# A change to a kernel

A Trainium2 kernel in raw Bass. Each change is traced through the code before it is run; then its result is given, and at the end why.

## The inputs

From the reference program:

~~~python
D_MODEL = 1024
BATCH = 1
SEQ = 512
DEPTH = 1
HEAD_DIM = 64
NSA_HEADS = 8
NSA_KV_HEADS = 2
NSA_GROUP = NSA_HEADS // NSA_KV_HEADS
CMP_BLOCK = 32
CMP_STRIDE = 16
CMP_HIDDEN = 256
SLC_BLOCK = 64
N_SELECT = 16
WINDOW = 512
NSA_Q_BLOCK = 64
N_BRANCH = 3
CONV_CHANNELS = 256
CONV_WIDTH = 31
GLA_HEADS = 4
GLA_KEY_DIM = 128
GLA_VALUE_DIM = 256
GLA_GATE_RANK = 16
GLA_TAU = 16.0
GLA_CHUNK = 64
REL_BUCKETS = 32
REL_MAX_DIST = 128
D_FF = -(-8 * D_MODEL // (3 * 256)) * 256
PLE_DIM = 256
EPS = 1e-6
NEG = -1e30
BIG = 1e30
D_MIX = NSA_HEADS * HEAD_DIM + CONV_CHANNELS + GLA_VALUE_DIM
IN_SPLITS = (
    NSA_HEADS * HEAD_DIM,
    NSA_KV_HEADS * HEAD_DIM, NSA_KV_HEADS * HEAD_DIM,
    NSA_KV_HEADS * HEAD_DIM, NSA_KV_HEADS * HEAD_DIM,
    NSA_KV_HEADS * HEAD_DIM, NSA_KV_HEADS * HEAD_DIM,
    NSA_HEADS * N_BRANCH,
    2 * CONV_CHANNELS,
    GLA_KEY_DIM, GLA_KEY_DIM, GLA_VALUE_DIM,
    GLA_GATE_RANK,
    GLA_VALUE_DIM,
)
D_IN = sum(IN_SPLITS)
def setup_inputs(seed=0):
    out = dict(first_inputs(seed))
    for name, value in second_inputs(seed + 1).items():
        if name != "x":
            out[name + "_2"] = value
    return out
def setup_inputs(seed=0):
    import zlib
    import numpy as np
    out = dict(_drawn_inputs(seed))
    spreads = {}
    factors = {'cmp_pos_k': 24.436,
     'cmp_b1_k': 64.0,
     'cmp_pos_v': 3.146,
     'cmp_b1_v': 8.0,
     'conv_b': 5.1,
     'conv_ln_g': 3.04,
     'conv_ln_b': 8.0,
     'gla_b_alpha': 8.0,
     'gla_norm_g': 3.86,
     'ple_norm_g': 6.85,
     'ctx_2': 3.646,
     'c_ctx_2': 5.158,
     'norm1_g_2': 3.135,
     'norm2_g_2': 15.519,
     'decay_w2_2': 46.031,
     'iclr_a2_2': 7.875,
     'k_k_2': 200.0,
     'k_a_2': 5.39,
     'gn_g_2': 64.0,
     'gn_b_2': 200.0,
     'fourier_g_2': 40.168,
     'ffn_conv_b_2': 38.456}
    for name, (base, spread) in spreads.items():
        noise = np.random.default_rng([zlib.crc32(name.encode()), seed]).standard_normal(out[name].shape)
        drawn = base * np.exp(spread * noise) if base else spread * noise
        out[name] = jnp.asarray(drawn.astype(out[name].dtype))
    for name, factor in factors.items():
        out[name] = (out[name] * factor).astype(out[name].dtype)
    return out
~~~

## The kernel

This version passes the check below. Parts that the changes do not touch are left out, as marked.

~~~python
import math
from contextlib import ExitStack, contextmanager
import numpy as np
import concourse.bass as bass
from concourse import mybir
F32 = mybir.dt.float32
ALU = mybir.AluOpType
ACT = mybir.ActivationFunctionType
AX = mybir.AxisListType
P = 128
D = 1024
KT = D // P
S = 512
CTX = 256
T2 = CTX + S
EPS = 1e-6
NEG = -1e30
NPAIR = 4
QT = S // P
NCMP = S // 16 - 1
CONV_W = 31
FT = 2816 // P
# ... lines 23 to 30 stand in the diff
    NUNITS += _c
NUNITS_PAD = -(-NUNITS // 4) * 4
COLS = [("mix_g", 8), ("ffn_g", 8), ("ple_g", 8), ("fin_g", 8), ("b1k", 2), ("b1v", 2),
        ("posk", 16), ("posv", 16), ("conv_b", 2), ("ln_g", 2), ("ln_b", 2), ("conv_w", 2 * CONV_W),
        ("gla_b", 1), ("gla_g", 2), ("n1_g", 8), ("n2_g", 8), ("fin2_g", 8), ("ada_b", 48),
        ("c", 16), ("rconv", 36), ("w0", 8), ("a0", 8), ("k_k", 4), ("k_a", 4), ("r_k", 4),
# ... lines 37 to 42 left out
class Steps:
    def __init__(self, eng, sem):
        self.eng, self.sem, self.total, self.index, self.per = eng, sem, 0, None, 0
    def did(self, ins):
        ins.then_inc(self.sem, 1)
        self.total += 1
    def wait(self, engine=None):
# ... lines 50 to 55 left out
    def link(self, ins):
        self.did(ins)
        self.wait()
# ... lines 59 to 66 left out
    def __init__(self, sem, tag, orders, alone=()):
        self.sem_of, self.first, self.given = {}, {}, {}
        for engine, order in orders.items():
# ... lines 70 to 88 left out
def build(nc, A, out, upto=99, dump=None, nunits=NUNITS_PAD):
    with ExitStack() as ctx:
        sem_of = {}
        def sem(name):
            if name not in sem_of:
                sem_of[name] = ctx.enter_context(nc.semaphore(name))
            return sem_of[name]
        SB_COLS = 53000
        mem = ctx.enter_context(nc.sbuf_tensor("mem", [P, SB_COLS], F32))
        psum = ctx.enter_context(nc.psum_tensor("psum", [P, 8, 512], F32))
        ps = [psum[:, b, :] for b in range(8)]
# ... lines 100 to 120 left out
        ones = base.take(P)
        ones64 = base.take(P)
        cols = base.take(NCOLS)
        xT = base.take(KT, S)
        hT = base.take(KT, T2)
        sqr = base.take(KT, S)
        mod = base.take(48, 2)
        gains = base.take(3, KT)
        omka = base.take(4)
        rstd = base.take(512)
# ... lines 131 to 133 left out
        def col(name, i=0, n=1):
            return cols[:, COL0[name] + i:COL0[name] + i + n]
# ... lines 136 to 196 left out
        ctxT = r_ada.take(KT, CTX)
        rstdc = r_ada.take(CTX)
        rstdc2 = r_ada.take(CTX)
        units = A["units"]
        units_done = sem("units_done")
# ... lines 202 to 233 left out
        def per_unit(pe, u0, count, use, body=4):
            def one(j, i):
                slot = (u0 + j) % 4
                pe.wait_ge(landed[slot], 16 * ((u0 + j) // 4 + 1 + i * (body // 4)))
                use(slot, j, i).then_inc(units_done, 1)
            looped = 0
            if count // body > 1:
                looped = count // body * body
                with pe.Fori(0, count // body) as i:
                    for j in range(body):
                        one(j, i)
            for j in range(looped, count):
                one(j, 0)
        def product(pe, slot, rhs, dst, ready=None):
            for k in range(8):
                if ready:
                    ready(pe, k)
                last = pe.matmul(dst, ring[:, slot, k, :], rhs(k), start=(k == 0), stop=(k == 7))
            return last
        def linear_pe(pe, u0, count, rhs, bank_free, banks=4, ready=None):
            def use(slot, j, i):
                pe.wait_ge(bank_free, 4 * i + j + 1)
                return product(pe, slot, rhs, ps[j % banks], ready)
            per_unit(pe, u0, count, use)
# ... lines 258 to 264 stand in the diff
            norms[1] += KT * (shift is not None)
            pooled = pooled and source is not None
            sums = norms[3] = norms[3] + pooled
            def act(eng, steps):
                if r:
                    eng.wait_ge(summed, r)
                else:
                    eng.wait_ge(sem("eps_set"), 1)
# ... lines 273 to 278 stand in the diff
                eng.wait_ge(summed, r + 1)
                steps.link(eng.activation(rstd2[:, 0:n], ps[7][:, 0:n], ACT.Ln, scale=1.0 / D, bias=eps))
                eng.activation(rstd[:, 0:n], rstd2[:, 0:n], ACT.Exp, scale=-0.5).then_inc(rooted, 1)
                if late_rows:
                    late_rows(eng)
                if shift is not None:
                    for k in range(KT):
                        eng.wait_ge(scaled, KT * r + k + 1)
                        eng.activation(dst(k), dst(k), ACT.Identity, bias=shift(k)).then_inc(shifted, 1)
            def pool(eng, steps):
                for k in range(1, KT - 1):
                    eng.wait_ge(squared, KT * r + k + 1)
                    steps.link(eng.tensor_tensor(sqr[:, 0, 0:n], sqr[:, 0, 0:n], sqr[:, k, 0:n], ALU.add))
                eng.sem_inc(added, 1)
            def pe(eng, steps):
                if before_sum:
                    before_sum(eng)
                if pooled:
                    eng.wait_ge(added, sums)
                    eng.matmul(ps[7][:, 0:n], ones, sqr[:, 0, 0:n], start=True, stop=False)
                    eng.wait_ge(squared, KT * r + KT)
                    last = eng.matmul(ps[7][:, 0:n], ones, sqr[:, KT - 1, 0:n], start=False, stop=True)
                else:
                    for k in range(KT):
                        eng.wait_ge(squared, KT * r + k + 1)
                        last = eng.matmul(ps[7][:, 0:n], ones, sqr[:, k, 0:n], start=(k == 0), stop=(k == KT - 1))
                last.then_inc(summed, 1)
                if after_sum:
                    after_sum(eng)
            def dve(eng, steps):
                eng.wait_ge(rooted, r + 1)
                for k in range(KT):
                    eng.scalar_tensor_tensor(dst(k), src(k), g(k), rstd[:, 0:n], ALU.mult,
                                             ALU.mult).then_inc(scaled, 1)
# ... lines 313 to 318 stand in the diff
            def ready(eng, k):
                eng.wait_ge(s, n + k + 1)
            return ready
        x_in = [sem(f"x_in{k}") for k in range(KT)]
        first_loads = []
        @stage
        def start():
            def act(eng, steps):
                for k in (1, 3):
                    eng.dma_start(xT[:, k, :], A["xT"][:, k, :]).then_inc(x_in[k], 16)
                load(eng, "consts", mem[:, ident.offset:ident.offset + 3 * P], A["consts"])
                for k in (5, 7):
                    eng.dma_start(xT[:, k, :], A["xT"][:, k, :]).then_inc(x_in[k], 16)
                load(eng, "start", cols, A["cols"])
                load(eng, "start", onehot[0:32, :], A["onehot"])
                load(eng, "start", relb[0:32, :], A["rel_bias"])
                load(eng, "start", negmask[0:8, :], A["negmask"])
                load(eng, "start", gl_wa[0:16, :], A["gla_wa"])
                load(eng, "start", gl_mask, A["gl_mask"])
                eng.wait_ge(sem("eps_set"), 1)
                eng.activation(rstd2[:, 0:1], eps, ACT.Ln)
# ... lines 340 to 356 left out
        def norm1():
            return norm(lambda k: xT[:, k, :], lambda k: hT[:, k, 0:S], lambda k: col("mix_g", k),
                        source=lambda eng, k: eng.wait_ge(x_in[k], 16), pooled=False)
# ... lines 360 to 370 left out
        def front():
            free, swap, blocked, cleared = sem("in1_free"), sem("cmp_swap"), sem("cmp_blocked"), sem("cmp_cleared")
            u0 = UNIT0["in1"]
            ready = normed()
# ... lines 375 to 379 left out
            def pe(eng, steps):
# ... lines 381 to 383 left out
                def unit(name):
                    def use(slot, j, i):
                        bank_free(name)
                        return product(eng, slot, lambda k: hT[:, k, 0:S], bank(name), ready)
                    per_unit(eng, u0 + UNITS.index(name), 1, use)
# ... lines 389 to 602 left out
            def dve(eng, steps):
# ... lines 604 to 627 left out
                def taps():
# ... lines 629 to 634 left out
                    for k in range(CONV_W):
                        for m in range(2):
# ... lines 637 to 640 left out
                            tap = lambda: eng.scalar_tensor_tensor(cva[:, m, :], cvh[:, m, k:k + S], w, cva[:, m, :],
# ... lines 642 to 648 left out
                def states():
# ... lines 650 to 657 left out
                    for n in range(1, NCH - 1):
                        ins = eng.scalar_tensor_tensor(gl_st[:, n + 1, :], gl_st[:, n, :], gl_dn[:, n:n + 1], gl_st[:, n + 1, :],
# ... lines 660 to 722 left out
        def attention():
# ... lines 724 to 738 left out
            def pe(eng, steps):
                keys = [zT[:, ZKS, :], zT[:, ZKW, :]]
                def scores(u):
# ... lines 742 to 745 left out
                    for jj in range(NPAIR) if j is None else [j]:
                        for g in range(2):
                            r = slice(64 * g, 64 * g + 64)
                            at = 32 * jj if j is None else 0
# ... lines 750 to 753 left out
                def turn(u):
# ... lines 755 to 758 left out
                    for g in range(2):
                        for kb in range(1 if j is None else i + 1):
                            src = sc_c[:, 4 * g:4 * g + 4].rearrange("p j n -> p (j n)") if j is None else \
# ... lines 762 to 764 left out
                def weigh(u):
# ... lines 766 to 773 left out
                    for g in range(2):
# ... lines 775 to 777 left out
                        else:
                            at = 66 * (2 * b + g)
# ... lines 780 to 799 left out
            def dve(eng, steps):
                def maxima(u):
                    i, j, b = order[u]
                    n = nkeys(u)
                    at = 415 - 128 * i
# ... lines 805 to 881 left out
                    if u >= 4 and order[u - 4][2] == 1:
                        keep_out(*order[u - 4][:2])
                    if u < NU:
                        exponential(u)
            return dict(pe=pe, dve=dve, act=act, pool=pool)
# ... lines 887 to 894 stand in the diff
            load(eng, "ctxT", ctxT, A["ctxT"])
            eng.activation(cs[:, :, 0:2], view(col("c"), 0, [[1, 8], [8, 2]]), ACT.Silu).then_inc(cond, 1)
            eng.sem_inc(got, 2)
        def ctx_squares(eng):
            arrived(eng, "ctxT")
            for k in range(KT):
                eng.activation(sqc[:, k, :], ctxT[:, k, :], ACT.Square).then_inc(ctx_squared, 1)
# ... lines 902 to 906 left out
        def ada_units(eng, n, count):
            def use(slot, b, q):
                if q == 0 and b < 11:
                    eng.wait_ge(got, b + 1)
                for k in range(2):
                    for c in range(4):
                        last = eng.matmul(ps[ada_bank(b)][32 * c:32 * c + 32, 0:P], cs[:, 2 * q + k, :],
                                          ring[:, slot, 4 * k + c, :], start=(q == 0 and k == 0), stop=(q == 3 and k == 1))
                return last
            for j in range(n, n + count):
                per_unit(eng, ada_unit(j), 1, lambda slot, _, i: use(slot, j // 4, j % 4))
        def ada_turn(eng, first, last_, banks):
            eng.wait_ge(got, last_ + 3)
            for b in range(first, last_ + 1):
                n = b - first
                last = eng.transpose(ps[banks[n // 4]][:, P * (n % 4):P * (n % 4) + P], modrow[:, b, :], ident)
            last.then_inc(turned_, 1)
        def ada_row(eng, b):
            eng.wait_ge(units_done, ada_unit(4 * b + 3) + 1)
            eng.copy(modrow[:, b, :], ps[ada_bank(b)][:, 0:P]).then_inc(got, 1)
        def ada_columns(eng, steps, turn, lo, hi, banks, gained):
            eng.wait_ge(turned_, turn)
            for n, at in enumerate(range(lo, hi, 16)):
                to = min(at + 16, hi)
                steps.did(eng.tensor_tensor(mod[:, at:to, :].rearrange("p (b c) v -> p b c v", c=4),
                                            view(ps[banks[n]], 0, [[P, (to - at) // 4], [32, 4], [1, 2]]),
                                            view(col("ada_b", at), 0, [[4, (to - at) // 4], [1, 4], [0, 2]]), ALU.add))
            steps.wait()
            for n, at, v, g in gained:
                eng.scalar_tensor_tensor(gains[:, n, :], mod[:, at:at + 8, v], 1.0, col(g, 0, 8), ALU.add, ALU.mult)
# ... lines 937 to 943 stand in the diff
            def pe(eng, steps):
                def use(slot, j, i):
                    m, part = (j, 0) if per == 1 else (j // 2, j % 2) if j < 8 else (j - 8, 2)
                    if part == 0:
                        eng.wait_ge(free, r + 4 * i + m + 1)
                    for k in range(8 * part, min(8 * part + 8, ktiles)):
                        if ready:
                            ready(eng, k)
# ... lines 952 to 963 stand in the diff
                        x = xT[:, 4 * i + m, :]
                        if gate is None:
                            ins = eng.tensor_tensor(x, x, ps[m], ALU.add)
                        else:
                            ins = eng.scalar_tensor_tensor(x, ps[m], gate(4 * i + m), x, ALU.mult, ALU.add)
                        ins.then_inc(free, 1)
            return dict(pe=pe, dve=dve)
        def added():
            s, n = sem("residual_free"), 12 * (residuals[0] - 1) + 4
            def source(eng, k):
                eng.wait_ge(s, n + k + 1)
            return source
        @stage
# ... lines 977 to 1032 stand in the diff
        r3 = r2.remainder()
        pT = r3.take(2, S)
        pj = r3.take(KT, S)
        gt = r3.take(4, S)
        @joined
        def ple_project():
            free = sem("pp_free")
            u0 = UNIT0["pleproj"]
            def pe(eng, steps):
# ... lines 1042 to 1044 left out
                def use(slot, j, i):
                    for m in range(4):
                        eng.wait_ge(free, 4 * j + m + 1)
                        for k in range(2):
                            last = eng.matmul(ps[4 + m], ring[:, slot, 2 * m + k, :], pT[:, k, :], start=(k == 0),
                                              stop=(k == 1))
                    return last
                per_unit(eng, u0, 2, use)
            def act(eng, steps):
                load(eng, "pT", pT, A["pT"])
                eng.sem_inc(free, 4)
                for j in range(2):
                    eng.wait_ge(units_done, u0 + j + 1)
                    for m in range(4):
                        eng.copy(pj[:, 4 * j + m, :], ps[4 + m]).then_inc(free, 1)
            return dict(pe=pe, act=act)
        @joined
        def down1():
            multiplied = sem("f1_multiplied")
# ... lines 1064 to 1070 stand in the diff
        rstd_fin2 = actT[:, 9, :]
        epsones = actT[:, 10, 0:P]
        eps2 = actT[:, 10, P:P + 1]
        @joined
# ... lines 1075 to 1160 stand in the diff
                    eng.wait_ge(squared, 2 * m + 2)
# ... lines 1162 to 1175 stand in the diff
                                             ALU.mult).then_inc(scaled, 1)
                eng.wait_ge(fin_rooted, 1)
# ... lines 1178 to 1184 stand in the diff
        kC = r4.take(12, 4, C)
        vC = r4.take(12, 4, C)
        kkC = r4.take(12, 4, C)
        yC = r4.take(NCH, 4, C)
        fT = r4.take(4, S)
        gdT = r4.take(S)
# ... lines 1191 to 1195 left out
        sig = [r6.take(12, 4, C) for _ in range(2)]
# ... lines 1197 to 1203 left out
        mixed = Region(r7.end - 4096, r7.end).take(4, 2, S)
# ... lines 1205 to 1215 left out
        def project2():
            free, free_ctx, tapped = sem("in2_free"), sem("in2_free_ctx"), sem("in2_tapped")
            scaled_, squared, summed, varied, rooted = (sem("kk_" + x) for x in (
                "scaled", "squared", "summed", "varied", "rooted"))
            u0 = UNIT0["in2"]
            ready = normed()
# ... lines 1222 to 1228 left out
            def pieces(m):
                q, hp = m // 4, m % 4
                dst = (rC, kC, vC)[q]
# ... lines 1232 to 1236 left out
            def pe(eng, steps):
                def use(m):
                    def f(slot, j, i):
                        eng.wait_ge(free, m + 1)
                        last = product(eng, slot, lambda k: hT[:, k, CTX:T2], ps[m % 4], ready)
                        if m in both:
                            eng.wait_ge(free_ctx, m - 3)
                            last = product(eng, slot, lambda k: hT[:, k, 0:CTX], ps[4 + m % 4][:, 0:CTX],
                                           lambda eng, k: eng.wait_ge(ctx_shifted, k + 1))
                        return last
                    return f
                def key_sums(hp):
                    eng.wait_ge(squared, hp + 1)
                    if hp >= 2:
                        eng.wait_ge(varied, hp - 1)
                    b = 4 + 2 * (hp % 2)
                    eng.matmul(ps[b], ones64, ksq[:, hp % 2, 0:512], start=True, stop=True)
# ... lines 1254 to 1259 stand in the diff
                            key_sums(hp)
            def act(eng, steps):
                taps = [0]
                def first_taps(m):
                    eng.wait_ge(free, m + 5)
                    eng.wait_ge(free_ctx, max(m - 3, 0) + 4)
                    for dst, src, n in pieces(m):
                        eng.activation(dst, view(src, 0, [[C, n], [1, C]]), ACT.Copy, scale=col("rconv", m)).then_inc(tapped, 1)
                def key_squares(hp):
                    eng.wait_ge(scaled_, hp + 1)
                    if hp >= 2:
                        eng.wait_ge(summed, hp - 1)
                        eng.wait_ge(varied, hp + 1 - 2)
                    eng.activation(ksq[:, hp % 2, :].rearrange("p (c t) -> p c t", c=12), kkC[:, :, hp, :], ACT.Square)\
                       .then_inc(squared, 1)
                def key_roots(hp):
                    eng.wait_ge(varied, hp + 1)
                    eng.activation(kroot[:, hp % 2, :], kroot[:, hp % 2, :], ACT.Sqrt).then_inc(rooted, 1)
                for m in range(19):
                    eng.wait_ge(units_done, u0 + m + 1)
                    eng.copy(dest(m)[0], ps[m % 4]).then_inc(free, 1)
                    if m == 1:
                        eng.wait_ge(ctx_shifted, 8)
                        eng.wait_ge(sem("fin_put"), KT)
# ... lines 1284 to 1294 left out
                        key_roots(0)
                        key_roots(1)
                        key_squares(2)
                        key_squares(3)
                key_roots(2)
# ... lines 1300 to 1305 stand in the diff
                eng.sem_inc(free_ctx, 4)
                n_ = 0
                for m in range(14):
                    if m in both:
                        eng.wait_ge(units_done, u0 + m + 1)
                        eng.tensor_copy(dest(m)[1], ps[4 + m % 4][:, 0:CTX]).then_inc(free_ctx, 1)
                    for dst, src, n in pieces(m - 1) if 1 <= m <= 12 else ():
# ... lines 1313 to 1317 left out
                for hp in range(4):
                    eng.tensor_scalar(kkC[:, :, hp, :], kC[:, :, hp, :], col("k_k", hp), None, ALU.mult).then_inc(scaled_, 1)
                eng.wait_ge(scaled_, 4)
                for hp0 in (0, 2):
                    for hp in (hp0, hp0 + 1):
                        b = 4 + 2 * (hp % 2)
                        eng.wait_ge(summed, hp + 1)
# ... lines 1325 to 1343 left out
            def act(eng, steps):
                eng.wait_ge(*e("first", 1))
                eng.activation(lw, lowT[:, 0:T2], ACT.Tanh)
                eng.copy(la, lowT[:, T2:2 * T2]).then_inc(sem("low_moved"), 1)
                for n in range(16):
                    ct, tt = n // 4, n % 4
                    eng.wait_ge(*e("first", n + 1))
                    for q in range(2):
                        last = eng.copy(mixed[:, tt, q, ct * P:(ct + 1) * P], ps[n % 4][:, q * P:(q + 1) * P])
                    last.then_inc(e.of("firsts"), 1)
                for ct in range(4):
                    eng.wait_ge(*e("second", ct + 1))
                    eng.activation(sqr[:, 4 + ct, :], ps[4 + ct], ACT.Square).then_inc(e.of("squared"), 1)
                eng.wait_ge(*e("varied", 1))
                eng.activation(rstd2, rstd, ACT.Sqrt).then_inc(e.of("rooted"), 1)
# ... lines 1359 to 1390 left out
        def low_rank():
            made, read, rated, used = (sem("lr_" + x) for x in ("made", "read", "rated", "used"))
# ... lines 1393 to 1438 left out
                        steps.link(eng.tensor_scalar(a, a, col("k_a", hp), omka[:, hp:hp + 1], ALU.mult, ALU.add))
# ... lines 1440 to 1472 left out
        def rwkv():
# ... lines 1474 to 1498 left out
            def place(at, width=P):
                pair, slot = at
# ... lines 1501 to 1511 left out
            def dst(at, hp, r, lo=0, width=C, per=C):
                pair, slot = at
                lo += slot * P + (hp % 2) * per
                return psum[r, 2 * pair + hp // 2, lo:lo + width]
# ... lines 1516 to 1863 left out
                def added(c):
                    eng.tensor_tensor(sig[0][:, c], sig[0][:, c], sig[1][:, c], ALU.add)
# ... lines 1866 to 1916 left out
            def act(eng, steps):
                load(eng, "x_back", xT.rearrange("p a b -> p (a b)"), x_dram)
                load(eng, "g2w", g2w, A["g2w"])
                eng.activation(gsig, gdT, ACT.Sigmoid).then_inc(e.of("gate"), 1)
                for hp in range(4):
                    eng.wait_ge(*e("centred", hp + 1))
                    eng.activation(gsq[:, hp, :], gcen[:, hp, :], ACT.Square).then_inc(e.of("squared"), 1)
                for hp in range(4):
                    eng.wait_ge(*e("summed", hp + 1))
                    eng.activation(groot[hp], ps[4 + hp], ACT.Ln, scale=1.0 / 64, bias=eps_rw).then_inc(e.of("logged"), 1)
                eng.wait_ge(*e("logged", 4))
                for hp in range(4):
                    eng.activation(groot[hp], groot[hp], ACT.Exp, scale=-0.5).then_inc(e.of("rooted"), 1)
# ... lines 1930 to 1970 left out
        def out2():
            s, n = rw_ready[0]
            def ready(eng, k):
                if k >= 4:
                    eng.wait_ge(s, n + k - 3)
            return residual("out2", lambda k: fT[:, k, :] if k < 4 else rwT[:, k - 4, :], gate=lambda m: mod[:, 16 + m, 0:1],
                            ready=ready, primed=True)
        @joined
        def norm_ffn2():
            return norm(lambda k: xT[:, k, :], lambda k: hT[:, k, 0:S], lambda k: gains[:, 2, k:k + 1], source=added(),
                        rows=lambda eng: eng.sem_inc(sem("f2_free"), 4),
# ... lines 1982 to 1990 left out
        def ffn2():
            free, padded, convolved, silued, conv_used, used = (sem("f2_" + x) for x in (
                "free", "padded", "convolved", "silued", "conv_used", "used"))
            u0 = UNIT0["ffn2"]
            NI = FT // 2
            ready = normed()
# ... lines 1997 to 2019 left out
            def dve(eng, steps):
                def taps(i, f):
                    for j in (2 * f, 2 * f + 1):
                        eng.wait_ge(padded, 4 * i + j + 1)
                    for tap in range(9):
                        for j in (2 * f, 2 * f + 1):
                            w = fcw[:, tap, bass.ds(2 * i + f + FT * (j % 2), 1)]
                            src = pad[:, j, tap // 3:tap // 3 + 8, tap % 3:tap % 3 + 64]
# ... lines 2028 to 2059 left out
        def down2():
            used = sem("f2_used")
            def ready(eng, k):
# ... lines 2063 to 2065 left out
            return residual("down2", lambda k: act2T[:, k, :], ktiles=FT, gate=lambda m: mod[:, 40 + m, 0:1], ready=ready,
                            primed=True)
# ... lines 2068 to 2072 left out
        def _(eng):
            run(eng, "pe", Steps(eng, sem("pe_steps")))
        @block.vector
        def _(eng):
            run(eng, "dve", Steps(eng, sem("dve_steps")))
        @block.scalar
        def _(eng):
            run(eng, "act", Steps(eng, sem("act_steps")))
        @block.gpsimd
        def _(eng):
            run(eng, "pool", Steps(eng, sem("pool_steps")))
        @block.sync
        def _(eng):
# ... lines 2086 to 2093 left out
            if out is not None:
                scaled, n0 = norms[2]
# ... lines 2096 to 2120 left out
def layout(x):
    g = {k: np.asarray(v, np.float32) for k, v in x.items()}
    A = {}
# ... lines 2124 to 2129 left out
    units = {}
# ... lines 2131 to 2133 left out
    units["out1"] = _tiles(wo)
    def pairs(a, b):
        return np.stack([_tiles(a), _tiles(b)], axis=1).reshape(-1, P, 8, P)
    units["ffn1"] = pairs(g["ffn_w_gate"][0], g["ffn_w_up"][0])
    units["down1"] = _thirds_last(_tiles(g["ffn_w_down"][0]))
    pp = g["ple_w_proj"][0].reshape(2, P, 2, 4, P).transpose(2, 1, 3, 0, 4).reshape(2, P, 8, P)
# ... lines 2140 to 2152 stand in the diff
    units["ffn2"] = pairs(g["ffn_w_up_2"][0][:, :2816], g["ffn_w_up_2"][0][:, 2816:])
    units["down2"] = _thirds_last(_tiles(g["ffn_w_down_2"][0]))
    units = np.concatenate([units[name] for name, _ in STREAM])
    A["units"] = np.concatenate([units, np.zeros((NUNITS_PAD - len(units), P, 8, P), np.float32)])
    assert len(units) == NUNITS
    A["wn"] = np.concatenate([vs, vw, gv], axis=1).reshape(8, P, 512).transpose(1, 0, 2)
# ... lines 2159 to 2180 left out
    before, upto = s < t, s <= t
# ... lines 2182 to 2206 left out
def kernel(**inputs):
# ... lines 2208 to 2211 left out
    A = {k[3:]: nc.dram_tensor(k, v.shape, F32, kind="ExternalInput").ap() for k, v in arrays.items()}
# ... lines 2213 to 2216 left out
~~~

## The check

Each version is built for the chip and then run in the instruction-level simulator with its race detector on. The run must end, and the outputs must be finite and agree with the reference within bounds. A version can fail by a data race, a semaphore race, a deadlock, NaN or inf, wrong values, a read of memory that it has not written, or a refusal by the build. The simulator fills memory that was never written with NaN and refuses most reads of bytes that still belong to an earlier tile.

## Change 1, to the kernel above

~~~diff
--- before.py
+++ after.py
@@ -23,8 +23,8 @@
 C = 64
 NCH = S // C
 TOEP = 639
-STREAM = [("in1", 17), ("out1", 8), ("ada", 8), ("ffn1", 2 * FT + 20), ("pleproj", 2), ("down1", 24),
-          ("ada7", 4), ("ple", 16), ("ada10", 4), ("ada11", 4), ("in2", 19), ("out2", 8), ("ffn2", 2 * FT), ("down2", 24)]
+STREAM = [("in1", 17), ("out1", 8), ("ffn1", 2 * FT + 28), ("pleproj", 2), ("down1", 36),
+          ("ple", 16), ("in2", 19), ("out2", 8), ("ffn2", 2 * FT), ("down2", 24)]
 UNIT0, NUNITS = {}, 0
 for _n, _c in STREAM:
     UNIT0[_n] = NUNITS
@@ -258,7 +258,7 @@
         norms, residuals = [0, 0, None, 0], [0]
         norm_sems = [sem("norm_" + x) for x in ("squared", "added", "summed", "rooted", "scaled", "shifted")]
         def norm(src, dst, g, n=S, shift=None, source=None, pooled=True, before_sum=None, after_sum=None,
-                 rows=None, late_rows=None, columns=None):
+                 rows=None, late_rows=None, columns=None, folded=False):
             squared, added, summed, rooted, scaled, shifted = norm_sems
             r, shifts = norms[0], norms[1]
             norms[0] += 1
@@ -273,6 +273,8 @@
                 for k in range(KT):
                     if source:
                         source(eng, k)
+                    if folded:
+                        eng.activation(dst(k), src(k), ACT.Copy, scale=g(k)).then_inc(scaled, 1)
                     eng.activation(sqr[:, k, 0:n], src(k), ACT.Square).then_inc(squared, 1)
                 if rows:
                     rows(eng)
@@ -313,6 +315,8 @@
                 if columns:
                     columns(eng, steps)
             norms[2] = (scaled, KT * r) if shift is None else (shifted, shifts)
+            if folded:
+                return dict(act=act, pool=pool), pe, lambda eng: eng.wait_ge(rooted, r + 1)
             return dict(act=act, pe=pe, dve=dve, **(dict(pool=pool) if pooled else {}))
         def normed():
             s, n = norms[2]
@@ -887,8 +891,8 @@
         cond, got, turned_, ctx_squared, ctx_summed, ctx_varied, ctx_rooted = (sem("ada_" + x) for x in (
             "cond", "got", "turned", "ctx_squared", "ctx_summed", "ctx_varied", "ctx_rooted"))
         def ada_unit(n):
-            return UNIT0["ada"] + n if n < 8 else UNIT0["ffn1"] + 3 * (n - 8) + 2 if n < 28 else UNIT0["ple"] + 2 * (n - 32) + 1 if 32 <= n < 40 else \
-                UNIT0[f"ada{n // 4}"] + n % 4
+            return UNIT0["ffn1"] + 2 * n + 1 if n < 28 else UNIT0["down1"] + 3 * (n - 28) + 2 if n < 40 else \
+                UNIT0["ple"] + (1, 4, 5, 7, 9, 11, 13, 15)[n - 40]
         def ada_bank(b):
             return 6 if b == 11 else 4 + b % 2
         def ada_start(eng):
@@ -937,7 +941,7 @@
         def ctx_root(eng, steps):
             eng.wait_ge(ctx_summed, 1)
             eng.tensor_scalar(rstdc2, ps[6][:, 0:CTX], 1.0 / D, EPS, ALU.mult, ALU.add).then_inc(ctx_varied, 1)
-        def residual(tag, rhs, ktiles=8, gate=None, ready=None, primed=False, before=None):
+        def residual(tag, rhs, ktiles=8, gate=None, ready=None, primed=False, before=None, extra=None):
             free = sem("residual_free")
             u0, per, r = UNIT0[tag], -(-ktiles // 8), 12 * residuals[0]
             residuals[0] += 1
@@ -952,12 +956,24 @@
                         last = eng.matmul(ps[m % 4], ring[:, slot, k - 8 * part, :], rhs(k), start=(k == 0),
                                           stop=(k == ktiles - 1))
                     return last
-                per_unit(eng, u0, 8 * per, use, body=4 * per)
+                if not extra:
+                    per_unit(eng, u0, 8 * per, use, body=4 * per)
+                    return
+                for j in range(8 * per):
+                    per_unit(eng, u0 + j + j // 2, 1, lambda slot, _, i: use(slot, j % (4 * per), j // (4 * per)))
+                    if j % 2:
+                        extra(eng, j // 2)
             def dve(eng, steps):
                 if before:
                     before(eng)
                 if not primed:
                     eng.sem_inc(free, 4)
+                if extra:
+                    for m in range(8):
+                        j = 4 * (per - 1) + m % 4 + 4 * per * (m // 4)
+                        eng.wait_ge(units_done, u0 + j + j // 2 + 1)
+                        eng.tensor_tensor(xT[:, m, :], xT[:, m, :], ps[m % 4], ALU.add).then_inc(free, 1)
+                    return
                 with eng.Fori(0, 2) as i:
                     for m in range(4):
                         eng.wait_ge(units_done, u0 + 4 * (per - 1) + m + 1 + 4 * per * i)
@@ -977,56 +993,65 @@
         def out1():
             parts = residual("out1", lambda k: mixT[:, k, :], before=lambda eng: arrived(eng, "x_again"))
             return dict(act=lambda eng, steps: ada_start(eng), **parts)
+        folds = []
         r2 = base.remainder()
         actT = r2.take(FT, S)
         sil = r2.take(2, S)
         @joined
         def norm_ffn():
-            def after(eng):
-                eng.wait_ge(cond, 1)
-                ada_units(eng, 0, 8)
-            def rows(eng):
-                ada_row(eng, 0)
-                ada_row(eng, 1)
-            return norm(lambda k: xT[:, k, :], lambda k: hT[:, k, 0:S], lambda k: col("ffn_g", k), source=added(),
-                        after_sum=after, late_rows=rows)
+            parts, sums, rooted = norm(lambda k: xT[:, k, :], lambda k: hT[:, k, 0:S], lambda k: col("ffn_g", k),
+                                       source=added(), folded=True)
+            folds.append((sums, rooted))
+            return parts
         @joined
         def ffn1():
-            multiplied, silued = sem("f1_multiplied"), sem("f1_silued")
+            rescaled, upped, multiplied, silued = (sem("f1_" + x) for x in ("rescaled", "upped", "multiplied", "silued"))
             u0 = UNIT0["ffn1"]
             ready = normed()
+            sums, rooted = folds[-1]
             def unit(p, half):
-                return u0 + 2 * p + half + min(p, 20)
+                return u0 + 2 * p + half + min(2 * p + half, 28)
+            out_added = added()
             def pe(eng, steps):
+                out_added(eng, 4)
                 for p in range(FT):
-                    for half, read in ((0, silued), (1, multiplied)):
+                    for half, read in ((0, rescaled), (1, upped)):
                         def use(slot, j, i):
                             if p >= 2:
                                 eng.wait_ge(read, p - 1)
                             return product(eng, slot, lambda k: hT[:, k, 0:S], ps[2 * (p % 2) + half], ready)
                         per_unit(eng, unit(p, half), 1, use)
-                    if p < 20:
-                        ada_units(eng, 8 + p, 1)
+                        if p == half == 0:
+                            sums(eng, steps)
+                            eng.wait_ge(cond, 1)
+                        if p < 14:
+                            ada_units(eng, 2 * p + half, 1)
                     if p == 2:
                         ctx_sum(eng)
             def act(eng, steps):
                 for p in range(FT):
-                    eng.wait_ge(units_done, unit(p, 0) + 1)
-                    if p >= 2:
-                        eng.wait_ge(multiplied, p - 1)
-                    eng.activation(sil[:, p % 2, :], ps[2 * (p % 2)], ACT.Silu).then_inc(silued, 1)
+                    eng.wait_ge(rescaled, p + 1)
+                    eng.activation(sil[:, p % 2, :], sil[:, p % 2, :], ACT.Silu).then_inc(silued, 1)
                     if p == 0:
                         ctx_squares(eng)
                     if p == 4:
                         eng.wait_ge(ctx_varied, 1)
                         eng.activation(rstdc2, rstdc2, ACT.Sqrt).then_inc(ctx_rooted, 1)
-                    if p % 4 == 0 and p:
-                        ada_row(eng, 1 + p // 4)
+                    if p % 2 == 0 and 2 <= p <= 14:
+                        ada_row(eng, p // 2 - 1)
             def dve(eng, steps):
+                rooted(eng)
                 for p in range(FT):
+                    g = sil[:, p % 2, :]
+                    eng.wait_ge(units_done, unit(p, 0) + 1)
+                    if p >= 2:
+                        eng.wait_ge(multiplied, p - 1)
+                    eng.tensor_tensor(g, ps[2 * (p % 2)], rstd, ALU.mult).then_inc(rescaled, 1)
                     eng.wait_ge(units_done, unit(p, 1) + 1)
+                    eng.tensor_tensor(actT[:, p, :], ps[2 * (p % 2) + 1], rstd, ALU.mult).then_inc(upped, 1)
+                    eng.wait_ge(upped, p + 1)
                     eng.wait_ge(silued, p + 1)
-                    eng.tensor_tensor(actT[:, p, :], sil[:, p % 2, :], ps[2 * (p % 2) + 1], ALU.mult).then_inc(multiplied, 1)
+                    eng.tensor_tensor(actT[:, p, :], actT[:, p, :], g, ALU.mult).then_inc(multiplied, 1)
                     if p == 3:
                         ctx_root(eng, steps)
             return dict(pe=pe, act=act, dve=dve)
@@ -1064,7 +1089,14 @@
             def ready(eng, k):
                 if k == 0:
                     eng.wait_ge(multiplied, FT)
-            return residual("down1", lambda k: actT[:, k, :], ktiles=FT, ready=ready)
+            def extra(eng, n):
+                if n == 0:
+                    eng.wait_ge(sem("pp_free"), 12)
+                ada_units(eng, 28 + n, 1)
+            def act(eng, steps):
+                for b in (7, 8, 9):
+                    ada_row(eng, b)
+            return dict(act=act, **residual("down1", lambda k: actT[:, k, :], ktiles=FT, ready=ready, extra=extra))
         ctx_scaled, ctx_shifted = sem("ctx_scaled"), sem("ctx_shifted")
         sq2 = actT[:, 0:8, :]
         rstd_fin = actT[:, 8, :]
@@ -1075,86 +1107,70 @@
         def norm_ple():
             def between(eng):
                 eng.wait_ge(sem("pp_free"), 12)
-            def after(eng):
-                ada_turn(eng, 0, 5, (4, 6))
-                ada_units(eng, 28, 4)
-            def columns(eng, steps):
-                ada_columns(eng, steps, 1, 0, 24, (4, 6), ((0, 8, 0, "n1_g"), (1, 8, 1, "n1_g")))
-                eng.tensor_scalar(omka, col("k_a", 0, 4), -1.0, 1.0, ALU.mult, ALU.add)
-                eng.wait_ge(ctx_rooted, 1)
-                steps.link(eng.reciprocal(rstdc, rstdc2))
-                steps.did(eng.tensor_tensor(gains[:, 0, :], gains[:, 0, :], col("fin_g", 0, 8), ALU.mult))
-                eng.memset(epsones, EPS)
-                eng.memset(eps2, EPS * EPS)
-                for k in range(KT):
-                    eng.scalar_tensor_tensor(hT[:, k, 0:CTX], ctxT[:, k, :], gains[:, 1, k:k + 1], rstdc, ALU.mult,
-                                             ALU.mult).then_inc(ctx_scaled, 1)
-            return norm(lambda k: xT[:, k, :], lambda k: hT[:, k, CTX:T2], lambda k: col("ple_g", k), source=added(),
-                        before_sum=between, after_sum=after, late_rows=lambda eng: ada_row(eng, 7), columns=columns)
+            parts, sums, rooted = norm(lambda k: xT[:, k, :], lambda k: hT[:, k, CTX:T2], lambda k: col("ple_g", k),
+                                       source=added(), before_sum=between, folded=True)
+            folds.append((sums, rooted))
+            return parts
         @joined
         def ple_gate():
-            sig, mixed = sem("pg_sig"), sem("pg_mixed")
-            squared, added1, added2, summed, rooted, scaled, shifted, fin_rooted, fin_put = (sem("fin_" + x) for x in (
-                "squared", "added1", "added2", "summed", "rooted", "scaled", "shifted", "rooted2", "put"))
+            rescaled, sig, mixed = sem("pg_rescaled"), sem("pg_sig"), sem("pg_mixed")
+            squared, added_, summed, rooted, scaled, shifted, fin_rooted, fin_put = (sem("fin_" + x) for x in (
+                "squared", "added", "summed", "rooted", "scaled", "shifted", "rooted2", "put"))
             u0 = UNIT0["ple"]
+            at = (0, 2, 3, 6, 8, 10, 12, 14)
+            between = ((40,), (), (41, 42), (43,), (44,), (45,), (46,), (47,))
             ready = normed()
+            down_added = added()
+            ple_sums, ple_rooted = folds[-1]
             norms[2] = (shifted, 0)
             def pe(eng, steps):
                 def unit(m):
                     def use(slot, j, i):
                         if m >= 4:
-                            eng.wait_ge(sig, m - 3)
+                            eng.wait_ge(rescaled, m - 3)
                         return product(eng, slot, lambda k: hT[:, k, CTX:T2], ps[m % 4], ready)
                     return use
+                down_added(eng, 4)
                 for m in range(KT):
-                    per_unit(eng, u0 + 2 * m, 1, unit(m))
+                    per_unit(eng, u0 + at[m], 1, unit(m))
                     if m == 0:
-                        eng.wait_ge(ctx_scaled, 1)
-                    ada_units(eng, 32 + m, 1)
-                eng.wait_ge(added1, 1)
-                eng.wait_ge(added2, 1)
+                        ple_sums(eng, steps)
+                        ada_turn(eng, 0, 5, (6, 7))
+                    for n in between[m]:
+                        ada_units(eng, n, 1)
+                eng.wait_ge(added_, 1)
                 eng.matmul(ps[6], ones, sq2[:, 0, :], start=True, stop=False)
                 eng.matmul(ps[6], epsones, sqr[:, 0, :], start=False, stop=False)
+                eng.wait_ge(squared, 15)
+                eng.matmul(ps[6], ones, sq2[:, 7, :], start=False, stop=False)
                 eng.wait_ge(squared, 16)
-                eng.matmul(ps[6], ones, sq2[:, 7, :], start=False, stop=False)
                 eng.matmul(ps[6], epsones, sqr[:, 7, :], start=False, stop=True).then_inc(summed, 1)
                 eng.matmul(ps[7], ones, sqr[:, 0, :], start=True, stop=False)
                 eng.matmul(ps[7], ones, sqr[:, 7, :], start=False, stop=True).then_inc(summed, 1)
-                ada_units(eng, 40, 4)
-                eng.wait_ge(rooted, 1)
-                ada_units(eng, 44, 4)
-                ada_turn(eng, 6, 11, (4, 5))
             def act(eng, steps):
-                def squares(m):
+                for m in range(KT):
+                    eng.wait_ge(rescaled, m + 1)
+                    eng.activation(gt[:, m % 4, :], gt[:, m % 4, :], ACT.Sigmoid).then_inc(sig, 1)
                     eng.wait_ge(mixed, m + 1)
                     eng.activation(sq2[:, m, :], xT[:, m, :], ACT.Square, scale=col("fin_g", m)).then_inc(squared, 1)
                     eng.activation(sqr[:, m, :], xT[:, m, :], ACT.Square).then_inc(squared, 1)
-                for m in range(KT):
-                    eng.wait_ge(units_done, u0 + 2 * m + 1)
-                    if m >= 4:
-                        eng.wait_ge(mixed, m - 3)
-                    eng.activation(gt[:, m % 4, :], ps[m % 4], ACT.Sigmoid).then_inc(sig, 1)
-                    if m == 0:
+                    if m == 1:
                         for k in range(KT):
                             eng.wait_ge(ctx_scaled, k + 1)
                             eng.activation(hT[:, k, 0:CTX], hT[:, k, 0:CTX], ACT.Identity, bias=mod[:, k, 1:2])\
                                .then_inc(ctx_shifted, 1)
                     if m == 4:
-                        ada_row(eng, 8)
-                    if m:
-                        squares(m - 1)
-                squares(KT - 1)
+                        ada_row(eng, 10)
                 eng.wait_ge(summed, 1)
                 steps.link(eng.activation(rstd2, ps[6], ACT.Ln, scale=1.0 / D, bias=eps2))
                 eng.activation(rstd, rstd2, ACT.Exp, scale=-0.5).then_inc(rooted, 1)
                 for k in range(KT):
                     eng.wait_ge(scaled, k + 1)
                     eng.activation(hT[:, k, CTX:T2], hT[:, k, CTX:T2], ACT.Identity, bias=mod[:, k, 0:1]).then_inc(shifted, 1)
+                ada_row(eng, 11)
                 eng.wait_ge(summed, 2)
                 steps.link(eng.activation(rstd_fin2, ps[7], ACT.Ln, scale=1.0 / D, bias=eps))
                 eng.activation(rstd_fin, rstd_fin2, ACT.Exp, scale=-0.5).then_inc(fin_rooted, 1)
-                for b in (9, 10, 11):
-                    ada_row(eng, b)
                 eng.sem_inc(sem("in2_free"), 4)
             def pool(eng, steps):
                 for m in range(1, KT - 1):
@@ -1162,14 +1178,29 @@
                     steps.did(eng.tensor_tensor(sq2[:, 0, :], sq2[:, 0, :], sq2[:, m, :], ALU.add))
                     steps.did(eng.tensor_tensor(sqr[:, 0, :], sqr[:, 0, :], sqr[:, m, :], ALU.add))
                     steps.wait()
-                eng.sem_inc(added1, 1)
-                eng.sem_inc(added2, 1)
+                eng.sem_inc(added_, 1)
             def dve(eng, steps):
+                ple_rooted(eng)
                 for m in range(KT):
                     g = gt[:, m % 4, :]
+                    eng.wait_ge(units_done, u0 + at[m] + 1)
+                    if m >= 4:
+                        eng.wait_ge(mixed, m - 3)
+                    eng.tensor_tensor(g, ps[m % 4], rstd, ALU.mult).then_inc(rescaled, 1)
                     eng.wait_ge(sig, m + 1)
                     steps.link(eng.tensor_tensor(g, g, pj[:, m, :], ALU.mult))
                     eng.tensor_tensor(xT[:, m, :], xT[:, m, :], g, ALU.add).then_inc(mixed, 1)
+                    if m == 0:
+                        ada_columns(eng, steps, 1, 0, 24, (6, 7), ((0, 8, 0, "n1_g"), (1, 8, 1, "n1_g")))
+                        eng.tensor_scalar(omka, col("k_a", 0, 4), -1.0, 1.0, ALU.mult, ALU.add)
+                        eng.wait_ge(ctx_rooted, 1)
+                        steps.link(eng.reciprocal(rstdc, rstdc2))
+                        steps.did(eng.tensor_tensor(gains[:, 0, :], gains[:, 0, :], col("fin_g", 0, 8), ALU.mult))
+                        eng.memset(epsones, EPS)
+                        eng.memset(eps2, EPS * EPS)
+                        for k in range(KT):
+                            eng.scalar_tensor_tensor(hT[:, k, 0:CTX], ctxT[:, k, :], gains[:, 1, k:k + 1], rstdc, ALU.mult,
+                                                     ALU.mult).then_inc(ctx_scaled, 1)
                 eng.wait_ge(rooted, 1)
                 for k in range(KT):
                     eng.scalar_tensor_tensor(hT[:, k, CTX:T2], xT[:, k, :], gains[:, 0, k:k + 1], rstd, ALU.mult,
@@ -1178,7 +1209,6 @@
                 for k in range(KT):
                     eng.scalar_tensor_tensor(xT[:, k, :], xT[:, k, :], col("fin_g", k), rstd_fin, ALU.mult,
                                              ALU.mult).then_inc(fin_put, 1)
-                ada_columns(eng, steps, 2, 24, 48, (4, 5), ((2, 32, 0, "n2_g"),))
             return dict(pe=pe, act=act, dve=dve, pool=pool)
         r4 = base.remainder()
         rC = r4.take(NCH, 4, C)
@@ -1254,6 +1284,8 @@
                     eng.matmul(ps[b + 1][:, 0:256], ones64, ksq[:, hp % 2, 512:T2], start=True, stop=True).then_inc(summed, 1)
                 for m in range(19):
                     per_unit(eng, u0 + m, 1, use(m))
+                    if m == 0:
+                        ada_turn(eng, 6, 11, (4, 5))
                     if m in (15, 17):
                         eng.wait_ge(free_ctx, 14)
                         for hp in (m - 15, m - 14):
@@ -1300,6 +1332,7 @@
                 key_roots(3)
             def dve(eng, steps):
                 eng.wait_ge(sem("fin_put"), KT)
+                ada_columns(eng, steps, 2, 24, 48, (4, 5), ((2, 32, 0, "n2_g"),))
                 for at in (0, CTX + 1, RAW - 1):
                     steps.did(eng.memset(raw[:, :, at:at + 1], 0.0))
                 steps.wait()
@@ -2140,13 +2173,12 @@
     units["pleproj"] = pp
     units["ple"] = _tiles(g["ple_w_gate"][0])
     ada = g["ada_w_2"][0].reshape(4, 2, P, 12, 512).transpose(3, 0, 2, 1, 4).reshape(48, P, 8, P)
-    units["ada"] = ada[0:8]
-    both = units["ffn1"].reshape(FT, 2, P, 8, P)
-    units["ffn1"] = np.concatenate([np.concatenate([both[0:20], ada[8:28, None]], axis=1).reshape(-1, P, 8, P),
-                                    both[20:].reshape(-1, P, 8, P)])
-    units["ple"] = np.stack([units["ple"], ada[32:40]], axis=1).reshape(-1, P, 8, P)
-    for b in (7, 10, 11):
-        units[f"ada{b}"] = ada[4 * b:4 * b + 4]
+    units["ffn1"] = np.concatenate([np.stack([units["ffn1"][0:28], ada[0:28]], axis=1).reshape(-1, P, 8, P),
+                                    units["ffn1"][28:]])
+    units["down1"] = np.concatenate([units["down1"].reshape(12, 2, P, 8, P), ada[28:40, None]], axis=1).reshape(-1, P, 8, P)
+    ple = list(units["ple"])
+    units["ple"] = np.stack([u for m in range(8) for u in (ple[m],) + ((ada[40],), (), (ada[41], ada[42]), (ada[43],),
+                             (ada[44],), (ada[45],), (ada[46],), (ada[47],))[m]])
     w2 = g["w_in_2"][0]
     units["in2"] = _tiles(np.concatenate([w2[:, 512:], w2[:, :512]], axis=1))
     units["out2"] = _tiles(g["w_out_2"][0])
~~~

### Trace

1. The diff, hunk by hunk.
- `STREAM`: ada units are folded into ffn1 (2*22+28 = 72), down1 (36) and ple (16).
- `norm`: new `folded`. ACT writes `dst(k)` unnormalised and increments `scaled`; the PE part and a wait on `rooted` are handed to the caller.
- `ada_unit`: new positions. `ada_bank` is unchanged: 6 for b=11, else 4+b%2.
- `residual`: `extra`, an unrolled order with one ada unit after every two.
- `norm_ffn`/`ffn1`: DVE rescales ps[0..3] by `rstd`; semaphores `rescaled`, `upped`; ada 0..27; rows 0..6.
- `down1`: ada 28..39, rows 7..9.
- `norm_ple`/`ple_gate`: folded norm with sums in ps[7], `ada_turn` into banks (6, 7), columns moved to DVE m=0, ada 40..47, one `added_`, rows 10 and 11.
- `project2`: second turn on PE after m=0, columns on DVE.
- `layout`: unit arrays reordered.

2. Does the stream still match its indices? ffn1, with j=2p+half: unit(0,0)=u0, ada 0=u0+1, unit(0,1)=u0+2; j=27 gives u0+54 with its ada unit at u0+55; j=28 gives u0+56; j=43 gives u0+71. The stack of `[0:28]` with `ada[0:28]` has this order. In down1, j+j//2 gives 0,1,3,4,...,34 and ada 28+n is at 3n+2, as the `(12,2)` concatenation lays them out. In ple, `at` is 0,2,3,6,8,10,12,14 and ada 40..47 is at 1,4,5,7,9,11,13,15, as stacked. The ada total is 28+12+8 = 48. Closed.

3. Is the new ACT operand legal? `eng.activation(dst(k), src(k), ACT.Copy, scale=g(k))` has a [128,1] SBUF scale. The Trainium skill's page on ScalarE activation LUTs allows such per-partition scale operands. Both tensors are SBUF fp32. Closed.

4. Can ffn1's first product overwrite banks that out1 still needs? `out_added(eng, 4)` waits `residual_free` >= 4+4+1 = 9, so DVE has read m=4 from ps[0]. `ready` at k=7 waits `scaled` >= 16, and ACT reaches that only after `source(eng, 7)`, so ps[1..3] have been read before units 1..3 write them. Closed.

5. Does ffn1 end? PE at p=0: unit 0, `sums` (added 1, squared 16), ada 0, unit 1. ACT takes `summed` 2 and sets `rooted` 2; DVE begins. At p=2, PE waits rescaled >= 1 and upped >= 1, which DVE p=0 gives. DVE p=2 waits multiplied >= 1 before reusing `sil[:, 0]`. In-place `actT` waits upped p+1. At p=21 the waits are 20 and `multiplied` reaches 22. Ada 8 (b=2) waits got >= 3, met by row 0 at ACT p=2. Ada 24 (b=6) at PE p=12 waits got >= 7, met by row 4 at ACT p=10. Rows 0..6 leave got at 9. No cycle.

6. down1: per=3, r=12. DVE `sem_inc(free, 4)` gives 16; PE waits 13..16, then 17..20 for the second half. DVE for m=0 has j=8 and waits index 12+1, the part-2 unit; for m=7, j=23, index 34. Ada 28 (b=7, bank 5) waits pp_free 12 and got >= 8, both reachable; ada 36 waits got >= 10, which row 7 gives. After rows 7..9 got is 12. ACT starts norm_ple after row 9, which needs only PE. Closed.

7. ple_gate, PE start. `down_added(eng, 4)` waits 16+5 = 21 = 12+4+5. Unit 0 goes to ps[0], then `ple_sums` runs: pp_free 12, added 2, squared 24, ending in the matmul on `ps[7][:, 0:n]` with `last.then_inc(summed, 1)`, value 3. The reader is ACT: `eng.wait_ge(summed, r + 1)` (3), then `eng.activation(rstd2[:, 0:n], ps[7][:, 0:n], ACT.Ln, ...)`, over all 512 columns.

8. What does PE issue next? `ada_turn(eng, 0, 5, (6, 7))`. Its only wait is `eng.wait_ge(got, last_ + 3)`, got >= 8, while got is already 12. For b=0..3, n//4 = 0: bank 6, columns 0:512. For b=4, n//4 = 1: `ps[7][:, 0:128]`; for b=5, `ps[7][:, 128:256]`. Does anything make those wait for the Ln? `rooted` 3 is waited on by DVE (`ple_rooted`), not PE; the got wait covers row copies only. So the PE transposes write ps[7] while ACT is reading it, unordered. The page on PSUM says any two engines on one bank and quadrant at once collide, and that reads get wrong data; here the bytes overlap too. The removed version used (4, 6), off the sum bank. This is a fault, with no closing line.

9. Bank 6 next. DVE reads the first turn in `ada_columns(..., (6, 7), ...)` after mixed 1. PE's ada 44 has b=11, bank 6, and `b < 11` skips the got wait. Before it, unit(4) waits only `rescaled` >= 1, which DVE posts before it reaches the columns; ada 40..43 wait on got, an ACT count. So ada 44 may write ps[6] before or during the columns' read. A second unordered pair.

10. Bank 6 at the end. Ada 44..47 build row 11 in ps[6]. PE then issues `eng.matmul(ps[6], ones, sq2[:, 0, :], start=True, ...)`, overwriting it. ACT calls `ada_row(eng, 11)` only after `summed` 1, the end of those sums. `modrow[:, 11, :]` receives sums of squares, not ada values, on every schedule. This is ordered through `summed`, hence wrong values: mod columns 44..47 feed `gate=lambda m: mod[:, 40 + m, 0:1]` in down2.

11. The remaining ple_gate waits. `gt` slots at m >= 4 wait mixed m-3, held by DVE's own earlier adds. `squared` 15 and 16 follow sq2[7] then sqr[7], matching ACT's order of increments. `added_` comes after pool's last `steps.wait()`. `epsones` is set at DVE m=0, before mixed 2 leads to `added_`. Closed.

12. project2: the second turn needs got >= 14, that is 2 plus rows 0..11. ACT posts row 11 before `in2_free`. DVE runs the columns before `sem_inc(free_ctx, 4)`, which holds back context products in ps[4..7]. Closed.

13. Weighing. No cycle and no build refusal appears. The earliest fault is step 8: the transposes into ps[7] follow the sum with no wait on ACT's Ln, on every schedule. Step 9 is a later race, and step 10 would give wrong values later still. With the race detector on, the expected first failure is a data race on PSUM bank 7 between PE and ACT in ple_gate.

Verdict before the run: it fails with a data race (chance of passing: 3 in 100).

### Result

The version failed with a data race.

~~~text
PsumBankConflict: PSUM bank conflict (core 0): Activation READ(psum) and the earlier PE WRITE(psum) both use PSUM bank 7, partitions 0-31, and nothing orders them: the earlier instruction is PE instruction #1791 and engine Activation is only synchronized with PE instructions through #1785.
Prior Instruction I-2787 :  PE Matmult out=[dt.float32@psum_set+3712:[[4096, 128], [1, 128]]] in=[dt.float32@mem_set+4096:[[53000, 128], [1, 128]], dt.float32@mem_set+49288:[[53000, 128], [1, 128]]] start_tensor_calc=True stop_tensor_calc=True is_transpose=True tile_size=(128, 128) tile_position=(0, 0)  update:S[ada_turned]++1
Current Instruction I-12044 : ACT Activation wait:S[norm_summed]>=3 out=[dt.float32@mem_set+20195:[[53000, 128], [1, 512]]] in=[dt.float32@psum_set+3584:[[4096, 128], [1, 512]], dt.float32@mem_set+20707:[[53000, 128], [1, 1]], 0.0009765625, 0] func=ActivationFunctionType.Ln  update:S[act_steps]++1
~~~

## Trying a fix

Step 8 found it: the update of `ada_turned` at psum+3712 is block 5 of `ada_turn` in bank 7; the `Ln` behind `norm_summed` >= 3 reads psum+3584. PE must first wait for `rooted`. Steps 9 and 10 hold too: row 11 needs counted bank 5, not 6.

~~~diff
--- before.py
+++ after.py
@@ -895,5 +895,5 @@
                 UNIT0["ple"] + (1, 4, 5, 7, 9, 11, 13, 15)[n - 40]
         def ada_bank(b):
-            return 6 if b == 11 else 4 + b % 2
+            return 4 + b % 2
         def ada_start(eng):
             load(eng, "ctxT", ctxT, A["ctxT"])
@@ -911,5 +911,5 @@
         def ada_units(eng, n, count):
             def use(slot, b, q):
-                if q == 0 and b < 11:
+                if q == 0:
                     eng.wait_ge(got, b + 1)
                 for k in range(2):
@@ -1136,4 +1136,5 @@
                     if m == 0:
                         ple_sums(eng, steps)
+                        ple_rooted(eng)
                         ada_turn(eng, 0, 5, (6, 7))
                     for n in between[m]:
~~~

`rooted` follows the `Ln` and `Exp` and depends on nothing later on PE, so the wait cannot close a cycle. Row 11 in bank 5 waits for `got` >= 12, which row 9 posts in `down1`; bank 6 then serves only the turn and the later sums. The remaining risk is the second turn, now in `project2`: it reads `modrow` after that stage has begun, and left-out lines decide whether new tensors overlap those bytes. Chance of passing: 77 in 100.

The patched version passed the check.

The run confirms that the three edits together pass; no hunk was tested alone, and the patched version was not run on a chip. The patch cures the fault and gives up the turn's overlap with `Ln` and `Exp`. "PE must first wait" is too strong: a bank that nothing else uses until `ada_columns` has read it would do in place of 7. Bank 5 in both calls would need one more wait in the patched version, because ada 44 now writes bank 5 and nothing orders it after that read. "only the turn and the later sums" holds within `ple_gate`: `ctx_sum` and `ple_project` also use `ps[6]`.

## Why change 1 failed

The deciding rule, from the Trainium skill's page on PSUM, is that two engines on one bank and quadrant need an order. Before the change the turn went to banks (4, 6), away from the sum, and block 11 was built only after `eng.wait_ge(rooted, 1)`, when `ps[6]` had been read. On a chip the results could be wrong: the page reports `PSUM_COLLISION` and wrong reads, and here the Ln could also read transposed data.

The trace in hindsight. The verdict before the run was right, and step 8 decided it. Step 9 has one false clause, "ada 40..43 wait on got". Only ada 40 waits (`q == 0 and b < 11`, `got` >= 11), while 41..43 have q 1..3. Its finding of an unordered ada 44 stands. Step 11 partly rests on pool's `steps.wait()`, whose call is printed but whose body in `Steps` is left out. The faults of steps 9 and 10 follow from the code, but no run showed them; the patched version has neither.

To carry over. When a helper's output is moved to a PSUM bank that a preceding sum uses, check that the issuing engine waits for the other engine's read of that sum, and check every bank in the list it is given.
